# A change to a kernel

A Trainium2 kernel in raw Bass. Each change is traced through the code before it is run; then its result is given, and at the end why.

## The inputs

From the reference program:

~~~python
D_MODEL = 1024
BATCH = 1
SEQ = 512
DEPTH = 1
DEC_BATCH = 8
DEC_SEQ = 4
PAST_LEN = 512
PAGE_SIZE = 128
MIX_WIDTH = D_MODEL
HG_HEADS = 4
HG_DIM = (MIX_WIDTH // 2) // HG_HEADS
HG_WIDTH = HG_HEADS * HG_DIM
HG_CHUNK = 32
MB_HEADS = 8
MB_DIM = (MIX_WIDTH - HG_WIDTH) // MB_HEADS
MB_WIDTH = MB_HEADS * MB_DIM
MB_BLOCK = 256
MB_TOPK = 3
MB_QBLK = 64
IN_WIDTHS = (HG_WIDTH, HG_WIDTH, HG_WIDTH, HG_WIDTH, MB_WIDTH, MB_WIDTH, MB_WIDTH)
IN_PROJ = sum(IN_WIDTHS)
MEM_LEN = 256
XA_HEADS = 4
XA_DIM = D_MODEL // XA_HEADS
N_GROUPS = 4
EXP_PER_GROUP = 8
N_EXPERTS = N_GROUPS * EXP_PER_GROUP
EXP_TOPK = 2
D_EXPERT = D_MODEL
MOE_BLK = 128
RMS_EPS = 1e-6
kernel_name = 'hymba_hgrn2_moba_hmoe_step'
~~~

The reference program's inputs, by name, type and shape:

~~~text
x_prompt: float32 [1, 512, 1024]
x_sample: float32 [8, 4, 1024]
state_hgrn: float32 [1, 8, 4, 128, 128]
cache_moba_k: float32 [1, 40, 128, 8, 64]
cache_moba_v: float32 [1, 40, 128, 8, 64]
cache_mem_k: float32 [1, 8, 256, 4, 256]
cache_mem_v: float32 [1, 8, 256, 4, 256]
page_table: int32 [8, 4]
mem_prompt: float32 [1, 256, 1024]
g_mix: float32 [1, 1024]
w_in: float32 [1, 1024, 3584]
hg_lb: float32 [2, 512]
hg_norm: float32 [1, 128]
w_out: float32 [1, 1024, 1024]
g_cross: float32 [1, 1024]
g_mem: float32 [1, 1024]
w_xq: float32 [1, 1024, 1024]
w_xk: float32 [1, 1024, 1024]
w_xv: float32 [1, 1024, 1024]
w_xo: float32 [1, 1024, 1024]
g_ffn: float32 [1, 1024]
w_grp: float32 [1, 1024, 4]
b_grp: float32 [1, 4]
w_exp: float32 [1, 1024, 32]
b_exp: float32 [1, 32]
w1: float32 [1, 32, 1024, 1024]
w3: float32 [1, 32, 1024, 1024]
w2: float32 [1, 32, 1024, 1024]
g_final: float32 [1024]
~~~

## The kernel

This version passes the check below. Parts that the changes do not touch are left out, as marked.

~~~python
from contextlib import ExitStack
import numpy as np
import concourse.bass as bass
from concourse import mybir
F32 = mybir.dt.float32
U32 = mybir.dt.uint32
I32 = mybir.dt.int32
ACT = mybir.ActivationFunctionType
ALU = mybir.AluOpType
AX = mybir.AxisListType.X
P = 128
D = 1024
KC = D // P
SEQ = 512
NT = SEQ // P
NB, NQ = 8, 4
NS = NB * NQ
TOK = SEQ + NS
TILES = [(i, P) for i in range(NT)] + [(NT, NS)]
HG, HD = 4, 128
# ... lines 21 to 23 left out
PAGE, NPG, NPHYS = 128, 4, 40
PAST = NPG * PAGE
XH, XD, MEM = 4, 256, 256
MT = MEM // P
# ... lines 28 to 72 left out
OUTS = [("y_prompt", (1, SEQ, D)), ("y_sample", (NB, NQ, D)), ("hg_prompt", (1, 1, HG, HD, HD)),
        ("mk_prompt", (1, 1, SEQ, MB, MD)), ("mv_prompt", (1, 1, SEQ, MB, MD)),
        ("xk_prompt", (1, 1, MEM, XH, XD)), ("xv_prompt", (1, 1, MEM, XH, XD)),
# ... lines 76 to 86 stand in the diff
    def add(eng, *name):
        jobs.append((name, eng))
    def turned(what, tiles):
        for i, _ in tiles:
            add("A", what, i, 0)
            add("V", what, i, 1)
    def all_of(eng, what, numbers=range(5)):
        for n in numbers:
            add(eng, what, n)
# ... lines 96 to 120 stand in the diff
        if h < MB:
# ... lines 122 to 165 left out
    def summed(what, turn, samples):
        for i, _ in TILES:
            add("V", what, 0, i)
# ... lines 169 to 187 stand in the diff
        for c in range(5):
# ... lines 189 to 216 left out
class Banks:
# ... lines 218 to 227 left out
        self.filled = sem("psum_filled")
        self.emptied = {"A": sem("act_emptied"), "V": sem("dve_emptied")}
    def bank(self, *name):
        return self.psum[self.number[name] % RING]
    def wait_filled(self, eng, *name):
        eng.wait_ge(self.filled, self.number[name] + 1)
    def wait_emptied(self, eng, *name):
        who = self.jobs[self.number[name]][1]
        eng.wait_ge(self.emptied[who], self.rank[name] + 1)
# ... lines 237 to 242 left out
    def empties(self, ins, *name):
        ins.then_inc(self.emptied[self.jobs[self.number[name]][1]], 1)
class Steps:
    def __init__(self, sem):
        self.sem, self.n = sem, 0
# ... lines 248 to 253 left out
def step_kernel(nc, a):
    with ExitStack() as ctx:
        def sb(name, shape, dt=F32):
            return ctx.enter_context(nc.sbuf_tensor(name, shape, dt))
        def sem(name):
            return ctx.enter_context(nc.semaphore(name))
        ring = sb("ring", [P, 12, 2, D])
        r_x = sb("r_x", [P, 5 * D])
        r_h = sb("r_h", [P, KC * TOK])
        r_mix = sb("r_mix", [P, KC * TOK])
        r_c = sb("r_c", [P, 16 * TOK])
        gain = sb("gain", [P, D])
        ident = sb("ident", [P, P])
# ... lines 267 to 275 left out
        before = sb("before", [P, P])
# ... lines 277 to 299 left out
        tok_rows = nc.dram_tensor("tok_rows", [TOK, D], F32, kind="Internal").ap()
        out_rows = nc.dram_tensor("out_rows", [NBLK * CAP, D], F32, kind="Internal").ap()
        def part(buf, at, *shape):
            n = int(np.prod(shape))
            v = buf[:, at:at + n]
            if len(shape) == 1:
                return v
            names = "abcd"[:len(shape)]
            kw = {c: s for c, s in zip(names[1:], shape[1:])}
            return v.rearrange(f"p ({' '.join(names)}) -> p {' '.join(names)}", **kw)
        flat = ring[:, :, :, :].rearrange("p a b n -> p (a b n)")
        W0, KV, TAIL = 0, 8192, 16384
        wslot = [part(flat, W0 + 4096 * n, KC, 512) for n in range(2)]
        xr = part(r_x, 0, 5, D)
        hT = part(r_h, 0, KC, TOK)
        mixT = part(r_mix, 0, KC, TOK)
        hn = [part(r_c, D * n, D) for n in range(2)]
        qh = part(r_c, 0, HG, TOK)
        fk = part(r_c, 4 * TOK, HG, TOK)
        mqT = part(r_c, 8 * TOK, 4, TOK)
        mkT = part(r_c, 12 * TOK, 4, TOK)
        vh = part(flat, TAIL, 5, 512)
        gh = part(flat, TAIL + 2560, 5, 512)
        mv = part(flat, TAIL + 5120, NT, 512)
        kds = part(flat, TAIL + 7168, 512)
        mkn = part(r_mix, 0, 5, 512)
# ... lines 326 to 340 left out
        s0 = part(r_h, 0, NB, HG, HD)
        kdx = part(r_x, 0, NB, 512)
# ... lines 343 to 349 stand in the diff
        ptS = part(r_c, TOK, NPG, P)
        ptn = part(r_c, TOK + 512, P)
# ... lines 352 to 357 left out
        memkT = part(flat, TAIL + 6144, KC, MEM)
        qT = part(r_c, 0, KC, TOK)
# ... lines 360 to 366 stand in the diff
        xptS = part(r_mix, MEM, MT, P)
# ... lines 368 to 390 left out
        J = Banks(nc, psum, sem)
        x_in = [sem(f"x{i}_in") for i in range(5)]
        gain0_in, gain_in = sem("gain0_in"), sem("gain_in")
        const_in = sem("const_in")
        page_in = sem("pages_in")
# ... lines 396 to 404 stand in the diff
        rooted = sem("rooted")
        normed = sem("normed")
# ... lines 407 to 413 left out
        qx_done = sem("qx_done")
# ... lines 415 to 421 left out
        out_mk, out_mv, out_s, out_mem, out_s0 = (sem(f"out_{n}") for n in ("mk", "mv", "s", "mem", "s0"))
        rows_out = [sem(f"rows{n}_out") for n in range(2)]
# ... lines 424 to 438 left out
        CONSTS = [(ident, "c_ident"), (maskd, "c_maskd"), (masko, "c_masko"), (masks, "c_masks"),
# ... lines 440 to 447 left out
        def rows(i):
            return P if i < NT else NS
        def tok(i):
            return slice(P * i, P * i + rows(i))
# ... lines 452 to 462 stand in the diff
            return w_moe[m][e][256 * q:256 * (q + 1), :].rearrange("(a p) n -> p a n", p=P)
        def load_pages(eng, dst, pool_name, b, s):
            for j in range(NPG):
                page = eng.value_load(a["page_table"][b:b + 1, j:j + 1], min_val=0, max_val=NPHYS - 1)
                src = a[pool_name][0][bass.ds(page, 1)].rearrange("a r h d -> (a r) (h d)")
                eng.dma_start(dst[:, j, :], src).then_inc(s, 16)
        @block.sync
        def _(sp):
            for i in range(NT):
                sp.dma_start(xr[:, i, :], x_rows[:, i, :]).then_inc(x_in[i], 16)
                if i == 0:
                    sp.dma_start(gain[:, :], a["g_mix"].to_broadcast([P, D])).then_inc(gain0_in, 16)
            sp.dma_start(xr[0:NS, NT, :], x_samp).then_inc(x_in[NT], 16)
            def weights(tag):
                n = WPOS[tag]
                name, col, _ = WBLOCKS[n]
                if n >= 2:
                    J.wait_filled(sp, *last[WBLOCKS[n - 2][2]])
                src = a[name][0].rearrange("(k p) n -> p k n", p=P)[:, :, 512 * col:512 * (col + 1)]
                sp.dma_start(wslot[n % 2], src).then_inc(w_in[n % 2], 16)
            def value_pages(g):
                for b in range(4 * g, 4 * g + 4):
                    load_pages(sp, vbuf[b % 4], "cache_moba_v", b, v_in)
            def mem_values(g):
# ... lines 487 to 499 stand in the diff
            for tag in ("xq0", "xq1", "xo0", "xo1"):
                weights(tag)
            J.wait_filled(sp, "XOs", 0, 1)
            mem_values(1)
            J.wait_filled(sp, "XOs", 1, 1)
# ... lines 505 to 511 stand in the diff
            with sp.Fori(1, NE) as e:
                for r in range(12):
                    sp.wait_ge(w_used, 12 * e + (r - 11))
                    sp.dma_start(ring[:, r, :, :], moe_chunk(r, e)).then_inc(wm_in[r], 16)
            sp.wait_ge(routed, 1)
            n_ov = sp.value_load(ovi[0:1, 0:1], min_val=0, max_val=XBLK)
            with sp.If(n_ov > 0):
                with sp.Fori(0, XBLK // 2) as j:
                    with sp.If(2 * j < n_ov):
                        for u in range(2):
                            ex = sp.value_load(ovi[0:1, bass.ds(2 * j + (u + 1), 1)], min_val=0, max_val=NE - 1)
                            for r in range(12):
                                sp.wait_ge(w_used, 24 * j + (12 * (NE + u) + r - 11))
                                sp.dma_start(ring[:, r, :, :], moe_chunk(r, ex)).then_inc(wm_in[r], 16)
            for i, r in TILES:
                sp.wait_ge(normed, 18 + i)
                sp.dma_start(y_rows[:, i, :] if i < NT else y_samp, yg[i][0][0:r, :]).then_inc(fin_out, 16)
# ... lines 529 to 535 stand in the diff
            pool.dma_start(lbl[:, :, :], a["hg_lb"].rearrange("l (h k) -> k l h", k=HD),
                           allow_slow_non_contiguous=True).then_inc(const_in, 16)
            pool.dma_start(ghn[:, :], a["hg_norm"].to_broadcast([P, HD])).then_inc(const_in, 16)
# ... lines 539 to 541 left out
            pool.dma_start(out_rows[NE * CAP:, :].rearrange("(p r) (c d) -> p (r c) d", p=P, d=P),
                           zeros[:, :].unsqueeze(1).to_broadcast([P, n, P])).then_inc(zeros_out, 16)
            pool.wait_ge(normed, 5)
            pool.memset(part(r_x, 0, 2048), 0.0).then_inc(zeroed, 1)
            pool.memset(part(flat, KV + 7 * TOK + 3 * P, 3 * SEQ), 0.0).then_inc(zeroed, 1)
# ... lines 547 to 552 left out
            J.wait_filled(pool, "hgT", NT)
# ... lines 554 to 579 stand in the diff
            pool.dma_start(wr[:, :, NG:36], a["w_exp"][0].rearrange("(k p) n -> p k n", p=P)).then_inc(rtw_in, 16)
            pool.dma_start(rt["bias"][:, 0:NG], a["b_grp"].to_broadcast([P, NG])).then_inc(rtw_in, 16)
            pool.dma_start(rt["bias"][:, NG:36], a["b_exp"].to_broadcast([P, NE])).then_inc(rtw_in, 16)
            pool.wait_ge(normed, 17)
            pool.dma_start(gain[:, :], a["g_final"].to_broadcast([P, D])).then_inc(gain_in, 16)
            pool.wait_ge(routed, 1)
            pool.wait_ge(rows_out[0], 48)
            pool.wait_ge(rows_out[1], 32)
# ... lines 588 to 607 left out
        def _(act):
# ... lines 609 to 615 left out
            def norm_root(n, src):
                r = src.shape[0]
                rstd_root(n, src, D, hn[n % 2][0:r, :])
            def evac(out, *name, view=None):
                J.wait_filled(act, *name)
                src = J.bank(*name)
# ... lines 622 to 634 stand in the diff
                s = J.bank("hf", c)
# ... lines 636 to 641 left out
            for c in range(5):
                J.wait_filled(act, "hq", c)
                if c >= 2:
                    J.wait_emptied(act, "hq", c - 2)
                n = SEQ if c < 4 else 128
# ... lines 647 to 655 stand in the diff
                act.activation(hgt["tb"], hgt["ta"], ACT.Exp).then_inc(hga, 1)
# ... lines 657 to 661 left out
                act.activation(hgt["dec"], hgt["dec"], ACT.Exp).then_inc(hga, 1)
# ... lines 663 to 683 stand in the diff
                s = J.bank("mq", c)
                if c < 4:
                    ins = act.activation(mqT[:, c, 0:SEQ], s, ACT.Copy, scale=MD ** -0.5)
                else:
# ... lines 688 to 695 stand in the diff
                else:
# ... lines 697 to 711 stand in the diff
                    ins = act.activation(gh[:, i, :], J.bank("hg", i), ACT.Exp, scale=-1.0)
                else:
                    for n in range(4):
# ... lines 715 to 720 stand in the diff
                evac(kds[0:NS, HD * h:HD * (h + 1)], "kds", h, view=lambda s: s[0:NS, 0:HD])
# ... lines 722 to 732 left out
            def turn_heads(i):
                evac(mixT[:, 0:HG, tok(i)], "hgT", i,
                     view=lambda s: s.rearrange("p (h t) -> p h t", h=HG)[:, :, 0:rows(i)])
# ... lines 736 to 770 left out
            for n in range(4):
                dst = (memk, memv)[n // 2]
# ... lines 773 to 808 left out
# ... lines 809 to 824 stand in the diff
# ... lines 825 to 877 left out
# ... lines 878 to 896 stand in the diff
            act.activation(rt["ex"], rt["ex"], ACT.Exp).then_inc(r_exp, 1)
            def pair(j):
                first = isinstance(j, int)
                act.wait_ge(xt_full, j + 1)
                act.activation(xT[:, 4:8, :], psum[1].rearrange("p (k t) -> p k t", k=4), ACT.Copy).then_inc(xt_free, 1)
# ... lines 902 to 938 left out
        def _(dve):
            st = Steps(v_step)
            def v(ins):
                st.did(ins)
                st.settle(dve)
            def evac(out, *name, view=None):
                J.wait_filled(dve, *name)
                src = J.bank(*name)
                J.empties(dve.tensor_copy(out, view(src) if view else src), *name)
# ... lines 948 to 955 left out
            def norm_scale(n, src, out):
                r = src.shape[0]
                dve.wait_ge(rooted, n + 1)
# ... lines 959 to 968 stand in the diff
# ... lines 969 to 982 left out
# ... lines 983 to 995 stand in the diff
# ... lines 996 to 1016 left out
                st.did(dve.tensor_tensor(cut(t["dec"], CH, 0, SEQ), b32[:, :, CH - 1:CH].to_broadcast([P, NCH, CH]),
                                         b32, ALU.subtract))
# ... lines 1019 to 1024 stand in the diff
# ... lines 1025 to 1034 left out
            def weights_inside(h):
                J.wait_filled(dve, "attd", h)
                J.empties(dve.copy_predicated(att[:, h, :], maskd[:, :].bitcast(U32), J.bank("attd", h)), "attd", h)
                J.wait_filled(dve, "atto", h)
                J.wait_emptied(dve, "attd", h)
                s = J.bank("atto", h)
                a4 = att[:, h, :].rearrange("p (c j u) -> p j c u", j=CH // SUB, u=SUB)
                for j in range(3):
                    st.did(dve.copy_predicated(a4[:, j + 1], masko[:, P * j:P * (j + 1)].bitcast(U32)
                                               .rearrange("p (c u) -> p c u", u=SUB),
                                               s[:, P * j:P * (j + 1)].rearrange("p (c u) -> p c u", u=SUB)))
                J.empties(dve.copy_predicated(atts[0:NS, NS * h:NS * (h + 1)],
                                              masks[:, 0:NS].bitcast(U32), s[0:NS, 3 * P:3 * P + NS]), "atto", h)
            def gated(i):
# ... lines 1049 to 1054 left out
                    ins = dve.tensor_tensor(g, J.bank("hg", i)[0:r, :], g, ALU.mult)
# ... lines 1056 to 1058 left out
                        ins = dve.tensor_tensor(g[:, c], J.bank("hg", i)[NS * n:NS * (n + 1), 0:P], g[:, c], ALU.mult)
                J.empties(ins, "hg", i)
# ... lines 1061 to 1073 stand in the diff
                    J.wait_filled(dve, "o", (n - 5) // 4)
                if n:
                    J.wait_emptied(dve, "U", n - 1)
                for h in range(HG):
                    u = J.bank("U", n)[:, HD * h:HD * (h + 1)]
                    dst = state[:, (n + 1) % 6, h, :]
# ... lines 1080 to 1206 left out
            def add_rows(tag, half, i):
# ... lines 1208 to 1211 left out
                else:
                    for n in range(4):
# ... lines 1214 to 1243 stand in the diff
            dve.wait_ge(gain_in, 32)
# ... lines 1245 to 1311 left out
            mem_keys_turned(7)
# ... lines 1313 to 1320 stand in the diff
                J.wait_filled(dve, "logit", i)
                J.empties(dve.tensor_tensor(lg[0:r, i, :], rt["bias"][0:r, :], J.bank("logit", i)[0:r, 0:36], ALU.add),
                          "logit", i)
            dve.wait_ge(gain_in, 48)
# ... lines 1325 to 1328 left out
            J.wait_emptied(dve, "logit", NT)
# ... lines 1330 to 1473 left out
        def _(pe):
            def turn(what, i, n, ready):
                r = rows(i)
                pe.wait_ge(normed, ready)
                for half in range(2):
                    J.wait_free(pe, what, i, half)
                    s = J.bank(what, i, half)
                    for k in range(4):
                        ins = pe.transpose(s[:, P * k:P * k + r], hn[n % 2][0:r, P * (4 * half + k):P * (4 * half + k + 1)],
                                           ident[0:r, 0:r])
                    J.fills(ins, what, i, half)
            def weights(tag):
                n = WPOS[tag]
                pe.wait_ge(w_in[n % 2], 16 * (n // 2 + 1))
                return wslot[n % 2]
# ... lines 1489 to 1494 left out
            def features_out(what, *key, chunks=range(5)):
                w = weights(what if not key else f"xq{key[0]}")
                for c in chunks:
                    if c == 0:
                        J.wait_free(pe, what, *key, "rows")
                        J.fills(quarters(J.bank(what, *key, "rows"), NT, w, hT), what, *key, "rows")
                    J.wait_free(pe, what, *key, c)
                    s = J.bank(what, *key, c)
                    if c < 4:
                        for k in range(KC):
                            ins = pe.matmul(s, w[:, k, P * c:P * (c + 1)], hT[:, k, 0:SEQ], start=(k == 0), stop=(k == KC - 1))
                    else:
                        J.wait_emptied(pe, what, *key, "rows")
                        ins = pe.transpose(s[:, 0:P], srows[:, :], ident[:, :])
                    J.fills(ins, what, *key, c)
            def rows_of(name, i, w, lhs):
                J.wait_free(pe, *name)
                if i == NT:
                    J.fills(quarters(J.bank(*name), i, w, lhs), *name)
                    return
                for k in range(KC):
                    ins = pe.matmul(J.bank(*name), lhs[:, k, tok(i)], w[:, k, :], start=(k == 0), stop=(k == KC - 1))
                J.fills(ins, *name)
            def weights_inside(h):
# ... lines 1519 to 1526 left out
                for j in range(3):
                    for i in range(NT):
                        c = slice(P * j + NS * i, P * j + NS * (i + 1))
                        pe.matmul(s[:, c], kb[j][:, tok(i)], hgt["qo"][:, c], start=True, stop=True)
# ... lines 1531 to 1548 stand in the diff
                s = J.bank("mkT", c)
                for n in range(4):
                    if c < 4:
                        ins = pe.transpose(s[:, P * n:P * (n + 1)], mkn[:, n, P * c:P * (c + 1)], ident[:, :])
# ... lines 1553 to 1571 stand in the diff
                for i in range(NT):
# ... lines 1573 to 1664 left out
            for n in range(4):
# ... lines 1666 to 1671 left out
                if n == 1:
                    for c in range(4):
# ... lines 1674 to 1676 left out
                        for m in range(4):
                            k, i = 2 * c + m // 2, m % 2
# ... lines 1679 to 1689 stand in the diff
                if b0 == 4:
                    pe.wait_ge(sc_free, 1)
                J.wait_emptied(pe, "KT", b0 + 1, 2)
                J.wait_emptied(pe, "KT", b0 + 1, 3)
# ... lines 1694 to 1752 left out
            sample_out(1)
# ... lines 1754 to 1780 stand in the diff
                J.wait_emptied(pe, "xq", 1, c)
            J.wait_emptied(pe, "memKT", 2)
            J.wait_emptied(pe, "memKT", 3)
            for h in range(XH + 1):
# ... lines 1785 to 1792 left out
                if h:
# ... lines 1794 to 1801 left out
                    for c in range(2):
                        J.wait_free(pe, "XOT", g, c)
                        for k in range(MT):
                            ins = pe.matmul(J.bank("XOT", g, c), memv[:, k, P * (2 * g + c):P * (2 * g + c + 1)], xpt[g % 2][:, k, :],
# ... lines 1806 to 1817 stand in the diff
# ... lines 1818 to 1820 left out
                J.wait_emptied(pe, "XKT", b0 + 1, 2)
                J.wait_emptied(pe, "XKT", b0 + 1, 3)
# ... lines 1823 to 1868 left out
# ... lines 1869 to 1876 stand in the diff
                J.wait_emptied(pe, "h3T", i, 1)
                for k in range(KC):
                    ins = pe.matmul(J.bank("logit", i)[0:rows(i), 0:36], hT[:, k, tok(i)], wr[:, k, :], start=(k == 0), stop=(k == KC - 1))
                J.fills(ins, "logit", i)
# ... lines 1881 to 1973 left out
~~~

## The check

Each version is built for the chip and then run in the instruction-level simulator with its race detector on. The run must end, and the outputs must be finite and agree with the reference within bounds. A version can fail by a data race, a semaphore race, a deadlock, NaN or inf, wrong values, a read of memory that it has not written, or a refusal by the build. The simulator fills memory that was never written with NaN and refuses most reads of bytes that still belong to an earlier tile. The race detector takes semaphore waits and drains, with what follows from them, as order. Queue order serves between TensorE's matmuls and transposes, except in the row-tile case below; on another engine it does not order a compute instruction's write after an earlier compute instruction's read, whatever the distance. It also counts as data races, when nothing orders them, two engines on one PSUM bank and 32-partition quadrant, reads included; two matmuls from different row tiles of one tiling mode into one bank and quadrant; and two Pool instructions in which different Q7 cores both read or both write the same 16 partitions, the cores being counted from each operand's start partition. A wait on an engine's compute instruction covers its earlier compute instructions. Most reads of SBUF or PSUM bytes last written under another tensor's name are refused, padding included.

## Change 1, to the kernel above

~~~diff
--- before.py
+++ after.py
@@ -76,11 +76,12 @@
         ("hg_sample", (1, NB, HG, HD, HD)), ("mk_sample", (1, NB, NQ, MB, MD)),
         ("mv_sample", (1, NB, NQ, MB, MD))]
 IN = {"hq": 0, "hf": 1, "hi": 2, "hg": 3, "mq": 4, "mk": 5, "mv": 6}
-WBLOCKS = [("w_in", IN[n], n) for n in ("hf", "hq", "mk", "mq", "mv", "hi", "hg")] + \
+WBLOCKS = [("w_in", IN[n], n) for n in ("mk", "hf", "hq", "mq", "mv", "hi", "hg")] + \
           [("w_xk", 0, "xk0"), ("w_xk", 1, "xk1"), ("w_xv", 0, "xv0"), ("w_xv", 1, "xv1"),
            ("w_out", 0, "o0"), ("w_out", 1, "o1"), ("w_xq", 0, "xq0"), ("w_xq", 1, "xq1"),
            ("w_xo", 0, "xo0"), ("w_xo", 1, "xo1")]
 WPOS = {n: i for i, (_, _, n) in enumerate(WBLOCKS)}
+LAST_HALF = [NT] + list(range(NT))
 RING = 6
 def plan_jobs():
     jobs = []
@@ -96,25 +97,26 @@
     def weights_inside(h):
         add("V", "attd", h)
         add("V", "atto", h)
-    turned("hT", TILES)
+    for i, _ in TILES:
+        turned("hT", TILES[i:i + 1])
+        if i:
+            add("A", "mk", i - 1)
+    add("A", "mk", NT)
     add("A", "hf", "rows")
     all_of("A", "hf")
     add("A", "hq", "rows")
     all_of("V", "hq")
-    all_of("A", "mk")
     add("A", "mq", "rows")
-    all_of("A", "mq", [0])
+    all_of("A", "mq")
+    all_of("A", "mkT")
     weights_inside(0)
-    all_of("A", "mq", [1, 2, 3, 4])
-    all_of("A", "mkT")
+    all_of("A", "mv")
     weights_inside(1)
-    all_of("A", "mv")
-    all_of("A", "hi", [0])
+    all_of("A", "hi")
     weights_inside(2)
-    all_of("A", "hi", [1, 2, 3, 4])
-    all_of("V", "hg", [0])
+    all_of("V", "hg", [0, 1, 2])
     weights_inside(3)
-    all_of("V", "hg", [1, 2, 3, 4])
+    all_of("V", "hg", [3, 4])
     all_of("A", "kdn", range(HG))
     all_of("A", "kds", range(HG))
     def moba_step(h):
@@ -169,19 +171,19 @@
             if i == 0:
                 for name in samples:
                     add("V", *name)
-        for i, _ in TILES:
+        for n, i in enumerate(LAST_HALF):
             add("V", what, 1, i)
-            if i >= 2:
-                turned(turn, TILES[i - 2:i - 1])
-            if what == "x2" and i == NT:
-                add("V", "logit", 0)
-                add("V", "logit", 1)
-        for i in (NT - 1, NT):
-            turned(turn, TILES[i:i + 1])
-            if what == "x2":
-                add("V", "logit", i - 1)
-        if what == "x2":
-            add("V", "logit", NT)
+            if n >= 2:
+                turned(turn, [(LAST_HALF[n - 2], 0)])
+        logit = [("logit", i) for i in LAST_HALF] if what == "x2" else []
+        for name in logit[:2]:
+            add("V", *name)
+        for n in (NT - 1, NT):
+            turned(turn, [(LAST_HALF[n], 0)])
+            for name in logit[n - 1:n]:
+                add("V", *name)
+        for name in logit[NT:]:
+            add("V", *name)
     summed("x1", "h2T", [("OsT", 1)])
     for half in range(2):
         add("A", "xq", half, "rows")
@@ -343,7 +345,7 @@
         qx = part(r_x, 4096, HG, NB * NS)
         pb = [[part(flat, KV + 512 * (4 * n + i), SEQ) for i in range(NT)] for n in range(2)]
         pt = [part(flat, KV + 4096 + 2048 * n, NT, SEQ) for n in range(2)]
-        kbuf = [part(r_x, 2048 * n, NPG, 512) for n in range(2)]
+        kbuf = [part(r_x, 0, NPG, 512), part(r_x, 2048, NPG, 512), part(r_c, 8 * TOK, NPG, 512)]
         vbuf = [part(flat, KV + 2048 * n, NPG, 512) for n in range(4)]
         kT = [part(r_h, 2048 * n, 4, PAST) for n in range(2)]
         sx = part(r_c, 0, PAST + NS)
@@ -360,7 +362,7 @@
         oT = part(r_c, 8 * TOK, KC, TOK)
         xp = [part(r_mix, 1024 * n, NT, MEM) for n in range(2)]
         xpt = [part(r_mix, 2048 + 1024 * n, MT, SEQ) for n in range(2)]
-        xkbuf = [part(flat, TAIL + 2048 * n, MT, D) for n in range(2)]
+        xkbuf = [part(flat, TAIL + 2048 * n, MT, D) for n in range(3)]
         xvbuf = [part(flat, KV + 2048 * n, MT, D) for n in range(4)]
         xkT = [part(r_h, 2048 * n, KC, MEM) for n in range(2)]
         xsx = part(r_mix, 0, MEM)
@@ -396,9 +398,9 @@
         w_in = [sem(f"wslot{n}_in") for n in range(2)]
         mem_in = sem("mem_in")
         s0_in = sem("s0_in")
-        k_in = [sem(f"k{n}_in") for n in range(2)]
+        k_in = [sem(f"k{n}_in") for n in range(3)]
         v_in = sem("v_in")
-        xk_in = [sem(f"xk{n}_in") for n in range(2)]
+        xk_in = [sem(f"xk{n}_in") for n in range(3)]
         xv_in = sem("xv_in")
         xr_in = sem("xr_in")
         rtw_in = sem("router_weights_in")
@@ -452,11 +454,11 @@
         last = {"hf": ("hf", 4), "hq": ("hq", 4), "mk": ("mk", 4), "mq": ("mq", 4), "mv": ("mv", 4),
                 "hi": ("hi", 4), "hg": ("hg", 4)}
         for n in range(2):
-            last[f"o{n}"] = ("x1", n, 4)
+            last[f"o{n}"] = ("x1", n, (NT, LAST_HALF[-1])[n])
             last[f"xk{n}"] = ("mem", n, 1)
             last[f"xv{n}"] = ("mem", 2 + n, 1)
             last[f"xq{n}"] = ("xq", n, 4)
-            last[f"xo{n}"] = ("x2", n, 4)
+            last[f"xo{n}"] = ("x2", n, (NT, LAST_HALF[-1])[n])
         w_moe = [a["w1"][0], a["w3"][0], a["w2"][0]]
         def moe_chunk(r, e):
             m, q = (r % 2, r // 2) if r < 8 else (2, r - 8)
@@ -487,13 +489,25 @@
                 for b in range(4 * g, 4 * g + 4):
                     sp.dma_start(xvbuf[b % 4], a["cache_mem_v"][0][b].rearrange("(m p) h d -> p m (h d)", p=P))\
                         .then_inc(xv_in, 16)
-            for tag in ("hf", "hq", "mk", "mq", "mv", "hi", "hg", "xk0", "xk1"):
+            def key_pages(b):
+                load_pages(sp, kbuf[b % 3], "cache_moba_k", b, k_in[b % 3])
+            for tag in ("mk", "hf", "hq", "mq", "mv", "hi", "hg", "xk0", "xk1"):
                 weights(tag)
             J.wait_filled(sp, "OT", 3)
             value_pages(0)
+            J.wait_emptied(sp, "Us", NB - 1)
+            key_pages(0)
+            key_pages(1)
+            sp.wait_ge(qx_done, 1)
+            key_pages(2)
             for tag in ("xv0", "xv1", "o0", "o1"):
                 weights(tag)
+            for b in range(3, 7):
+                J.wait_filled(sp, "KT", b - 3, 3)
+                key_pages(b)
             J.wait_filled(sp, "Os", 0)
+            J.wait_filled(sp, "KT", 4, 3)
+            key_pages(7)
             value_pages(1)
             J.wait_filled(sp, "Os", 1)
             mem_values(0)
@@ -505,7 +519,7 @@
             for r in range(4, 12):
                 sp.dma_start(ring[:, r, :, :], moe_chunk(r, 0)).then_inc(wm_in[r], 16)
             for half in range(2):
-                J.wait_filled(sp, "x2", half, NT)
+                J.wait_filled(sp, *last[f"xo{half}"])
                 slot = WPOS[f"xo{half}"] % 2
                 for r in (2 * slot, 2 * slot + 1):
                     sp.dma_start(ring[:, r, :, :], moe_chunk(r, 0)).then_inc(wm_in[r], 16)
@@ -529,7 +543,9 @@
             sp.wait_ge(fin_out, 80)
         @block.gpsimd
         def _(pool):
-            for buf, name in CONSTS[:8] + CONSTS[8:]:
+            for n, (buf, name) in enumerate(CONSTS):
+                if n == 1:
+                    pool.wait_ge(x_in[NT], 16)
                 full = buf[:, :] if len(buf.shape) == 2 else buf[:, :, :].rearrange("p a b -> p (a b)")
                 q = page_in if name == "c_ident" else const_in
                 pool.dma_start(full, a[name]).then_inc(q, 16)
@@ -554,26 +570,22 @@
             pool.dma_start(gain[:, :], a["g_mem"].to_broadcast([P, D])).then_inc(gain_in, 16)
             J.wait_emptied(pool, "Us", NB - 1)
             pool.dma_start(a["hg_sample"][0].rearrange("b h k v -> k b h v"), s0).then_inc(out_s0, 16)
-            for b in range(2):
-                load_pages(pool, kbuf[b], "cache_moba_k", b, k_in[b])
             pool.wait_ge(normed, 7)
             pool.dma_start(gain[:, :], a["g_cross"].to_broadcast([P, D])).then_inc(gain_in, 16)
-            for b in range(2, NB):
-                J.wait_filled(pool, "KT", b - 2, 3)
-                load_pages(pool, kbuf[b % 2], "cache_moba_k", b, k_in[b % 2])
             J.wait_filled(pool, "KT", NB - 1, 3)
             pool.dma_start(xr[:, 0:NT, :], x_rows).then_inc(xr_in, 16)
             pool.dma_start(xr[0:NS, NT, :], x_samp).then_inc(xr_in, 16)
             J.wait_filled(pool, "mem", 3, 1)
             pool.wait_ge(out_mem, 32)
             for b in range(NB):
-                if b >= 2:
-                    if b == 2:
-                        pool.wait_ge(normed, 12)
-                        pool.dma_start(gain[:, :], a["g_ffn"].to_broadcast([P, D])).then_inc(gain_in, 16)
-                    J.wait_filled(pool, "XKT", b - 2, 3)
-                pool.dma_start(xkbuf[b % 2], a["cache_mem_k"][0][b].rearrange("(m p) h d -> p m (h d)", p=P))\
-                    .then_inc(xk_in[b % 2], 16)
+                if b == 2:
+                    pool.wait_ge(normed, 12)
+                    pool.dma_start(gain[:, :], a["g_ffn"].to_broadcast([P, D])).then_inc(gain_in, 16)
+                    J.wait_filled(pool, "XOT", XH - 1, 1)
+                if b >= 3:
+                    J.wait_filled(pool, "XKT", b - 3, 3)
+                pool.dma_start(xkbuf[b % 3], a["cache_mem_k"][0][b].rearrange("(m p) h d -> p m (h d)", p=P))\
+                    .then_inc(xk_in[b % 3], 16)
             J.wait_filled(pool, "XOsT", 1, 1)
             wr = rt["wr"].rearrange("p (k n) -> p k n", k=KC)
             pool.dma_start(wr[:, :, 0:NG], a["w_grp"][0].rearrange("(k p) n -> p k n", p=P)).then_inc(rtw_in, 16)
@@ -622,13 +634,32 @@
                 J.empties(act.activation(out, view(src) if view else src, ACT.Copy), *name)
             def sample_rows(*what):
                 evac(srows[:, :], *what, "rows", view=lambda s: s[:, 0:P])
+            def turned(what, i):
+                evac(hT[:, 0:4, tok(i)], what, i, 0,
+                     view=lambda s: s.rearrange("p (k t) -> p k t", k=4)[:, :, 0:rows(i)])
+            def rows_evac(dst, what, i):
+                if i < NT:
+                    evac(dst, what, i)
+                    return
+                J.wait_filled(act, what, i)
+                for n in range(4):
+                    ins = act.activation(dst[0:NS, P * n:P * (n + 1)], J.bank(what, i)[NS * n:NS * (n + 1), 0:P], ACT.Copy)
+                J.empties(ins, what, i)
             for i, r in TILES:
                 act.wait_ge(x_in[i], 16)
                 if i >= 2:
                     J.wait_filled(act, "hT", i - 2, 1)
                 norm_root(i, xr[0:r, i, :])
-                evac(hT[:, 0:4, tok(i)], "hT", i, 0,
-                     view=lambda s, r=r: s.rearrange("p (k t) -> p k t", k=4)[:, :, 0:r])
+                if i:
+                    turned("hT", i - 1)
+                if i >= 2:
+                    rows_evac(mkn[:, i - 2, :], "mk", i - 2)
+            turned("hT", NT)
+            for i in (NT - 1, NT):
+                rows_evac(mkn[:, i, :], "mk", i)
+            J.wait_emptied(act, "mk", NT)
+            act.dma_start(a["mk_prompt"][0, 0].rearrange("(i p) h d -> p i (h d)", p=P), mkn[:, 0:NT, :]).then_inc(out_mk, 16)
+            act.dma_start(a["mk_sample"][0].rearrange("b t h d -> (b t) (h d)"), mkn[0:NS, NT, :]).then_inc(out_mk, 16)
             sample_rows("hf")
             for c in range(5):
                 J.wait_filled(act, "hf", c)
@@ -647,9 +678,10 @@
                 act.activation(qtmp[c % 2][:, 0:n], J.bank("hq", c)[:, 0:n], ACT.Exp, scale=-1.0).then_inc(exped, 1)
             act.wait_ge(hgd, 1)
             act.activation(lb[:, :], lb[:, :], ACT.Exp).then_inc(hga, 1)
-            def head_exps(h):
+            def head_log(h):
                 act.wait_ge(hgd, 2 * h + 2)
                 act.activation(hgt["lf"], fk[:, h, :], ACT.Ln).then_inc(hga, 1)
+            def head_exps(h):
                 act.wait_ge(hgd, 2 * h + 3)
                 b3 = hgt["b"][:, 0:SEQ].rearrange("p (c t) -> p c t", t=CH)
                 bs = hgt["b"][:, SEQ:TOK].rearrange("p (c t) -> p c t", t=NQ)
@@ -663,21 +695,6 @@
                 act.activation(dl[:, h, 0:NCH], b3[:, :, CH - 1], ACT.Exp).then_inc(hga, 1)
                 act.activation(dl[:, h, NCH:NCH + NB], bs[:, :, NQ - 1], ACT.Exp).then_inc(hga, 1)
                 act.activation(hgt["lf"], hgt["b"], ACT.Exp).then_inc(hga, 1)
-            def rows_evac(dst, what, i):
-                if i < NT:
-                    evac(dst, what, i)
-                    return
-                J.wait_filled(act, what, i)
-                for n in range(4):
-                    ins = act.activation(dst[0:NS, P * n:P * (n + 1)], J.bank(what, i)[NS * n:NS * (n + 1), 0:P], ACT.Copy)
-                J.empties(ins, what, i)
-            for i, r in TILES:
-                rows_evac(mkn[:, i, :], "mk", i)
-                if i == 1:
-                    head_exps(0)
-            J.wait_emptied(act, "mk", NT)
-            act.dma_start(a["mk_prompt"][0, 0].rearrange("(i p) h d -> p i (h d)", p=P), mkn[:, 0:NT, :]).then_inc(out_mk, 16)
-            act.dma_start(a["mk_sample"][0].rearrange("b t h d -> (b t) (h d)"), mkn[0:NS, NT, :]).then_inc(out_mk, 16)
             sample_rows("mq")
             for c in range(5):
                 J.wait_filled(act, "mq", c)
@@ -688,8 +705,10 @@
                     ins = act.activation(mqT[:, :, SEQ:TOK], s[:, 0:128].rearrange("p (c t) -> p c t", c=4),
                                          ACT.Copy, scale=MD ** -0.5)
                 J.empties(ins, "mq", c)
+                if c == 1:
+                    head_log(0)
                 if c == 2:
-                    head_exps(1)
+                    head_exps(0)
             for c in range(5):
                 if c < 4:
                     evac(mkT[:, c, 0:SEQ], "mkT", c)
@@ -697,15 +716,19 @@
                     evac(mkT[:, :, SEQ:TOK], "mkT", c, view=lambda s: s[:, 0:128].rearrange("p (c t) -> p c t", c=4))
             for i, r in TILES:
                 rows_evac(mv[:, i, :] if i < NT else mvs, "mv", i)
+                if i == 0:
+                    head_log(1)
                 if i == 1:
-                    head_exps(2)
+                    head_exps(1)
             J.wait_emptied(act, "mv", NT)
             act.dma_start(a["mv_prompt"][0, 0].rearrange("(i p) h d -> p i (h d)", p=P), mv).then_inc(out_mv, 16)
             act.dma_start(a["mv_sample"][0].rearrange("b t h d -> (b t) (h d)"), mvs[:, :]).then_inc(out_mv, 16)
             for i, r in TILES:
                 rows_evac(vh[:, i, :], "hi", i)
-                if i == 2:
-                    head_exps(3)
+                if i == 0:
+                    head_log(2)
+                if i == 1:
+                    head_exps(2)
             for i, r in TILES:
                 J.wait_filled(act, "hg", i)
                 if i < NT:
@@ -715,6 +738,10 @@
                         ins = act.activation(gh[0:NS, i, P * n:P * (n + 1)], J.bank("hg", i)[NS * n:NS * (n + 1), 0:P],
                                              ACT.Exp, scale=-1.0)
                 ins.then_inc(exped, 1)
+                if i == 0:
+                    head_log(3)
+                if i == 1:
+                    head_exps(3)
             for h in range(HG):
                 evac(kdn[:, :, h, :], "kdn", h, view=lambda s: s.rearrange("p (i k) -> p i k", i=NT))
             for h in range(HG):
@@ -809,16 +836,13 @@
             sample_exps(1)
             sample_probs(1)
             sample_out(1)
-            def turned(what, i):
-                evac(hT[:, 0:4, tok(i)], what, i, 0,
-                     view=lambda s: s.rearrange("p (k t) -> p k t", k=4)[:, :, 0:rows(i)])
-            for i, r in TILES:
-                if i >= 2:
-                    turned("h2T", i - 2)
-                    J.wait_filled(act, "h2T", i - 2, 1)
+            for n, i in enumerate(LAST_HALF):
+                if n >= 2:
+                    turned("h2T", LAST_HALF[n - 2])
+                    J.wait_filled(act, "h2T", LAST_HALF[n - 2], 1)
                 J.wait_emptied(act, "x1", 1, i)
-                norm_root(7 + i, xr[0:r, i, :])
-            for i in range(3, 5):
+                norm_root(7 + n, xr[0:rows(i), i, :])
+            for i in LAST_HALF[3:]:
                 turned("h2T", i)
             def scaled_q(half, c):
                 J.wait_filled(act, "xq", half, c)
@@ -878,19 +902,20 @@
             mem_exps(1)
             mem_probs(1)
             mem_out(1)
-            def stored_and_turned(i):
-                act.wait_ge(normed, 13 + i)
-                act.dma_start(tok_rows[P * i:P * i + rows(i), :], hn[i % 2][0:rows(i), :]).then_inc(rows_out[i % 2], 16)
+            def stored_and_turned(n):
+                i = LAST_HALF[n]
+                act.wait_ge(normed, 13 + n)
+                act.dma_start(tok_rows[P * i:P * i + rows(i), :], hn[n % 2][0:rows(i), :]).then_inc(rows_out[n % 2], 16)
                 turned("h3T", i)
-            for i, r in TILES:
-                if i >= 2:
-                    stored_and_turned(i - 2)
-                    J.wait_filled(act, "h3T", i - 2, 1)
-                    act.wait_ge(rows_out[i % 2], 16 * (i // 2))
+            for n, i in enumerate(LAST_HALF):
+                if n >= 2:
+                    stored_and_turned(n - 2)
+                    J.wait_filled(act, "h3T", LAST_HALF[n - 2], 1)
+                    act.wait_ge(rows_out[n % 2], 16 * (n // 2))
                 J.wait_emptied(act, "x2", 1, i)
-                norm_root(12 + i, xr[0:r, i, :])
-            for i in range(3, 5):
-                stored_and_turned(i)
+                norm_root(12 + n, xr[0:rows(i), i, :])
+            for n in range(3, 5):
+                stored_and_turned(n)
             act.wait_ge(r_exp_in, 1)
             act.activation(rt["ge"], rt["ge"], ACT.Exp).then_inc(r_exp, 1)
             act.wait_ge(r_exp_in, 2)
@@ -959,10 +984,15 @@
                 y = refined(y0[0:r, n:n + 1], ss[0:r, n:n + 1], D, [nt[0:r, k, n:n + 1] for k in range(3)], 1)
                 dve.scalar_tensor_tensor(out=out, in0=src, scalar=y, in1=gain[0:r, :], op0=ALU.mult, op1=ALU.mult)\
                     .then_inc(normed, 1)
+            def turned(what, i):
+                evac(hT[:, 4:8, tok(i)], what, i, 1,
+                     view=lambda s: s.rearrange("p (k t) -> p k t", k=4)[:, :, 0:rows(i)])
             dve.wait_ge(gain0_in, 16)
             for i, r in TILES:
                 norm_scale(i, xr[0:r, i, :], hn[i % 2][0:r, :])
-                evac(hT[:, 4:8, tok(i)], "hT", i, 1, view=lambda s, r=r: s.rearrange("p (k t) -> p k t", k=4)[:, :, 0:r])
+                if i:
+                    turned("hT", i - 1)
+            turned("hT", NT)
             dve.wait_ge(const_in, NCONST)
             dve.tensor_tensor(lb[:, :], lbl[:, 1, :], lbl[:, 0, :], ALU.subtract).then_inc(hgd, 1)
             for c in range(5):
@@ -983,13 +1013,13 @@
             v(dve.reciprocal(lb[:, :], lb[:, :]))
             v(dve.tensor_scalar(omlb[:, :], lb[:, :], -1.0, 1.0, ALU.mult, ALU.add))
             J.wait_emptied(dve, "hf", 4)
-            allf = fk.rearrange("p h t -> p (h t)")
-            v(dve.tensor_scalar(allf, allf, 1.0, None, ALU.add))
-            v(dve.reciprocal(allf, allf))
             dve.wait_ge(zeroed, 3)
             t = hgt
             def cut(x, size, lo, hi):
                 return x[:, lo:hi].rearrange("p (c t) -> p c t", t=size)
+            def gate_share(h):
+                v(dve.tensor_scalar(fk[:, h, :], fk[:, h, :], 1.0, None, ALU.add))
+                v(dve.reciprocal(fk[:, h, :], fk[:, h, :]))
             def decayed(h):
                 f = fk[:, h, :]
                 dve.tensor_scalar(f, f, omlb[:, h:h + 1], lb[:, h:h + 1], ALU.mult, ALU.add).then_inc(hgd, 1)
@@ -1019,6 +1049,8 @@
                 bs = cut(t["b"], NQ, SEQ, TOK)
                 dve.tensor_tensor(cut(t["dec"], NQ, SEQ, TOK), bs[:, :, NQ - 1:NQ].to_broadcast([P, NB, NQ]),
                                   bs, ALU.subtract).then_inc(hgd, 1)
+                if h == HG - 1:
+                    gated(0)
                 q, k = qh[:, h, :], fk[:, h, :]
                 dve.wait_ge(hga, 11 * h + 12)
                 st.did(dve.tensor_tensor(t["qd"], q, t["tb"], ALU.mult))
@@ -1061,13 +1093,17 @@
                 J.wait_emptied(dve, "hg", i)
                 g3 = g.rearrange("p (h v) -> p h v", h=HG)
                 st.did(dve.tensor_tensor(g3, g3, ghn[0:r, :].unsqueeze(1).to_broadcast([r, HG, HD]), ALU.mult))
+            gate_share(0)
             for h in range(HG):
                 decayed(h)
-                if h == HG - 1:
-                    gated(0)
+                if h < HG - 1:
+                    gate_share(h + 1)
+                else:
+                    gated(1)
+                    gated(2)
                 weights_inside(h)
-            for i in range(1, 5):
-                gated(i)
+            gated(3)
+            gated(4)
             def new_state(n):
                 J.wait_filled(dve, "U", n)
                 if n >= 5:
@@ -1214,30 +1250,28 @@
                         c = slice(P * n, P * (n + 1))
                         ins = dve.tensor_tensor(x[:, c], x[:, c], J.bank(tag, half, i)[NS * n:NS * (n + 1), 0:P], ALU.add)
                 J.empties(ins, tag, half, i)
-            def summed(what, turned, n0, meanwhile, logit=None):
-                def norm(i):
-                    norm_scale(n0 + i, xr[0:rows(i), i, :], hn[(n0 + i) % 2][0:rows(i), :])
-                def turn(i):
-                    evac(hT[:, 4:8, tok(i)], turned, i, 1,
-                         view=lambda s: s.rearrange("p (k t) -> p k t", k=4)[:, :, 0:rows(i)])
+            def summed(what, turn, n0, meanwhile, logit=None):
+                def norm(n):
+                    i = LAST_HALF[n]
+                    norm_scale(n0 + n, xr[0:rows(i), i, :], hn[(n0 + n) % 2][0:rows(i), :])
                 for i, _ in TILES:
                     add_rows(what, 0, i)
                     if i == 0:
                         meanwhile()
-                for i, _ in TILES:
+                for n, i in enumerate(LAST_HALF):
                     add_rows(what, 1, i)
-                    if i:
-                        norm(i - 1)
-                    if i >= 2:
-                        turn(i - 2)
+                    if n:
+                        norm(n - 1)
+                    if n >= 2:
+                        turned(turn, LAST_HALF[n - 2])
                 norm(NT)
                 if logit:
                     logit(0)
                     logit(1)
-                for i in (NT - 1, NT):
-                    turn(i)
+                for n in (NT - 1, NT):
+                    turned(turn, LAST_HALF[n])
                     if logit:
-                        logit(i - 1)
+                        logit(n - 1)
                 if logit:
                     logit(NT)
             dve.wait_ge(xr_in, 32)
@@ -1313,8 +1347,9 @@
             mem_probs(1)
             mem_out(1)
             lg = rt["lg"].rearrange("p (i n) -> p i n", n=36)
-            def logit(i):
-                if i == 0:
+            def logit(n):
+                i = LAST_HALF[n]
+                if n == 0:
                     dve.wait_ge(rtw_in, 64)
                     v(dve.memset(lg, 0.0))
                 r = rows(i)
@@ -1531,18 +1566,21 @@
                 ins = pe.matmul(s[0:NS, 3 * P:3 * P + NS], hgt["kd"][:, SEQ:TOK], hgt["qd"][:, SEQ:TOK], start=True, stop=True)
                 J.fills(ins, "atto", h)
             pe.wait_ge(page_in, 16)
+            w = wslot[WPOS["mk"] % 2]
+            def key_rows(i):
+                J.wait_emptied(pe, "hT", i, 0)
+                J.wait_emptied(pe, "hT", i, 1)
+                if i == 0:
+                    weights("mk")
+                rows_of(("mk", i), i, w, hT)
             for i, r in TILES:
                 turn("hT", i, i, i + 1)
-            J.wait_emptied(pe, "hT", NT, 0)
-            J.wait_emptied(pe, "hT", NT, 1)
+                if i:
+                    key_rows(i - 1)
+            key_rows(NT)
             features_out("hf")
             features_out("hq")
-            w = weights("mk")
-            for i, r in TILES:
-                rows_of(("mk", i), i, w, hT)
-            features_out("mq", chunks=[0])
-            weights_inside(0)
-            features_out("mq", chunks=[1, 2, 3, 4])
+            features_out("mq")
             J.wait_emptied(pe, "mk", NT)
             for c in range(5):
                 J.wait_free(pe, "mkT", c)
@@ -1553,19 +1591,19 @@
                     else:
                         ins = pe.transpose(s[:, NS * n:NS * (n + 1)], mkn[0:NS, NT, P * n:P * (n + 1)], ident[0:NS, 0:NS])
                 J.fills(ins, "mkT", c)
-            weights_inside(1)
+            weights_inside(0)
             w = weights("mv")
             for i, r in TILES:
                 rows_of(("mv", i), i, w, hT)
+            weights_inside(1)
             w = weights("hi")
-            rows_of(("hi", 0), 0, w, hT)
+            for i, r in TILES:
+                rows_of(("hi", i), i, w, hT)
             weights_inside(2)
-            for i in range(1, 5):
-                rows_of(("hi", i), i, w, hT)
             w = weights("hg")
-            rows_of(("hg", 0), 0, w, hT)
-            weights_inside(3)
-            for i in range(1, 5):
+            for i, r in TILES:
+                if i == 3:
+                    weights_inside(3)
                 rows_of(("hg", i), i, w, hT)
             for h in range(HG):
                 J.wait_free(pe, "kdn", h)
@@ -1679,11 +1717,11 @@
                             ins = pe.transpose(J.bank("memKT", c)[:, P * m:P * (m + 1)], memk[:, i, P * k:P * (k + 1)], ident[:, :])
                         J.fills(ins, "memKT", c)
             def keys_turned(b):
-                pe.wait_ge(k_in[b % 2], 16 * NPG * (b // 2 + 1))
+                pe.wait_ge(k_in[b % 3], 16 * NPG * (b // 3 + 1))
                 for c in range(4):
                     J.wait_free(pe, "KT", b, c)
                     for j in range(NPG):
-                        ins = pe.transpose(J.bank("KT", b, c)[:, P * j:P * (j + 1)], kbuf[b % 2][:, j, P * c:P * (c + 1)],
+                        ins = pe.transpose(J.bank("KT", b, c)[:, P * j:P * (j + 1)], kbuf[b % 3][:, j, P * c:P * (c + 1)],
                                            ident[:, :])
                     J.fills(ins, "KT", b, c)
             def scores(b0):
@@ -1754,27 +1792,27 @@
             def summed(what, wtag, lhs, turned, n0, meanwhile, samples, logit=None):
                 for half in range(2):
                     w = weights(f"{wtag}{half}")
-                    for i, r in TILES:
+                    for n, i in enumerate(LAST_HALF if half else range(NT + 1)):
                         if i == NT and half == 0:
                             J.wait_emptied(pe, *samples)
                         rows_of((what, half, i), i, w, lhs)
                         if i == 0 and half == 0:
                             meanwhile()
-                        if half and i >= 2:
-                            turn(turned, i - 2, n0 + i - 2, n0 + i - 1)
+                        if half and n >= 2:
+                            turn(turned, LAST_HALF[n - 2], n0 + n - 2, n0 + n - 1)
                 if logit:
                     logit(0)
                     logit(1)
-                for i in range(NT - 1, NT + 1):
-                    turn(turned, i, n0 + i, n0 + i + 1)
+                for n in (NT - 1, NT):
+                    turn(turned, LAST_HALF[n], n0 + n, n0 + n + 1)
                     if logit:
-                        logit(i - 1)
+                        logit(n - 1)
                 if logit:
                     logit(NT)
             J.wait_emptied(pe, "OsT", 0)
             summed("x1", "o", mixT, "h2T", 7, lambda: out_turned(1), ("OsT", 1))
-            J.wait_emptied(pe, "h2T", NT, 0)
-            J.wait_emptied(pe, "h2T", NT, 1)
+            J.wait_emptied(pe, "h2T", LAST_HALF[-1], 0)
+            J.wait_emptied(pe, "h2T", LAST_HALF[-1], 1)
             for half in range(2):
                 features_out("xq", half)
             for c in range(5):
@@ -1806,12 +1844,12 @@
                                             start=(k == 0), stop=(k == MT - 1))
                         J.fills(ins, "XOT", g, c)
             def mem_keys_turned(b):
-                pe.wait_ge(xk_in[b % 2], 16 * (b // 2 + 1))
+                pe.wait_ge(xk_in[b % 3], 16 * (b // 3 + 1))
                 for c in range(4):
                     J.wait_free(pe, "XKT", b, c)
                     for n in range(4):
                         k, i = 2 * c + n // 2, n % 2
-                        ins = pe.transpose(J.bank("XKT", b, c)[:, P * n:P * (n + 1)], xkbuf[b % 2][:, i, P * k:P * (k + 1)], ident[:, :])
+                        ins = pe.transpose(J.bank("XKT", b, c)[:, P * n:P * (n + 1)], xkbuf[b % 3][:, i, P * k:P * (k + 1)], ident[:, :])
                     J.fills(ins, "XKT", b, c)
             def mem_scores(b0):
                 if b0 == 0:
@@ -1869,8 +1907,9 @@
             mem_probs_turned(1)
             mem_out(1)
             wr = rt["wr"].rearrange("p (k n) -> p k n", k=KC)
-            def logit(i):
-                if i == 0:
+            def logit(n):
+                i = LAST_HALF[n]
+                if n == 0:
                     pe.wait_ge(rtw_in, 64)
                 J.wait_free(pe, "logit", i)
                 J.wait_emptied(pe, "h3T", i, 0)
~~~

### Trace

1. Hunks in order.
 - WBLOCKS puts "mk" first, and LAST_HALF = [4,0,1,2,3] is new.
 - plan_jobs interleaves hT with mk, regroups mq/mkT/mv/hi/hg around `weights_inside`, and reorders the second half of `summed` and its logits.
 - kbuf and xkbuf gain a third slot (r_c at 8*TOK, flat at TAIL+4096). k_in and xk_in become three semaphores each.
 - `last` for o/xo follows the new order.
 - Key pages move from Pool to SP. Pool's constants after the first wait for x_in[NT].
 - ACT, DVE and PE loops follow the new plan: `head_log` is split off, `gate_share` works per head, and norms and turns are indexed by n with i = LAST_HALF[n].

2. Weight slots. mk 0, hf 1, hq 2, mq 3, mv 4, hi 5, hg 6, xk0 7. hq reuses slot 0 after `("mk", 4)` is filled, and PE has met w_in[0] >= 16 by then. The next level is 32 for n=2, so each level has one meaning.

3. Does the opening deadlock on the six banks? Jobs: hT0 = 0,1; hT1 = 2,3; mk0 = 4; hT2 = 5,6; mk1 = 7; hT3 = 8,9; mk2 = 10; hT4 = 11,12; mk3 = 13; mk4 = 14. PE runs turn 0, turn 1, key_rows 0, turn 2 and so on, the same order. ACT empties hT0, hT1, mk0, hT2, mk1, hT3, mk2, hT4, mk3, mk4, which matches the A ranks. Middle: hT4 half 0 (job 11) needs job 5, emptied by ACT at i=3. Its norm_root(4) comes after mk1, which PE filled before turn 3. DVE scales i before it turns i-1. No cycle appears.

4. hn reuse there: `J.wait_filled(act, "hT", i - 2, 1)` precedes norm_root(i), so PE has finished reading that slot. mkn is now written before the hq phase. Whether qtmp shares r_mix with it lies in left-out lines.

5. Head pipeline. hga keeps one log plus ten exps per head, so `11 * h + 12` holds. Head 0: ACT logs after mq 1, with hgd 2 from decayed(0), which does not need PE's mkT. Head 1: head_log(1) after mv 0 needs decayed(1), behind DVE `weights_inside(0)`, which PE issues before mv. Head 3: hg0's exp, then head_log(3); DVE raises hgd 9, runs gated(0), then waits hga 45. ACT reaches it after hg1, and PE fills hg1 before weights_inside(3). DVE empties hg 0,1,2, attd3, atto3, hg 3,4, equal to the plan. `gate_share(h + 1)` settles through `v` before decayed(h+1) touches that head.

6. Key pages. Pages b=0,3,6 use k_in[0] at levels 64, 128, 192. Page 3 is issued after KT(0,3), so PE has passed 64 and read kbuf[0]. kbuf[2] covers r_c 4352 to 6400, inside mqT. SP first waits OT 3, Us and `qx_done`, which fits the last mqT reads, though the writer of qx is not printed. Page 3 also follows o1, which waits mem(3,1); PE's mem loop stands before keys_turned, so that does not block. Page 7 follows Os 0; whether PE turns KT 7 before Os 0 is in left-out lines.

7. xkbuf[2] ends at TAIL+6144, where memkT begins. Slot 2 waits for XOT(3,1), the last printed memv reader. Reuse waits XKT(b-3,3), and levels are 16*(b//3+1). Nothing open is visible.

8. The second halves. PE order: rows 4,0,1 with turn 4, 2 with turn 0, 3 with turn 1, then turns 2 and 3. The plan and ACT agree. norm index n0+n, slot parity and `normed` levels agree. rows_out gets three stores on slot 0 (48) and two on slot 1 (32), as Pool waits. PE's wait after x1 became `LAST_HALF[-1]`.

9. Which waits named NT as "the last tile"? `last[...]` and SP's x2 wait were updated. On DVE, after x2, an untouched line stands: `J.wait_emptied(dve, "logit", NT)`. The printed `dve.wait_ge(gain_in, 48)` precedes it; gain_in reaches 48 with g_ffn (g_mem 16, g_cross 32), so x2's summed, with its logit calls, falls between those two lines, in the left-out span.

10. Run the logits. `i = LAST_HALF[n]`: logit(0) is tile 4, logit(1) tile 0, then turned tile 2, logit(2) tile 1, turned tile 3, logit(3) tile 2, logit(4) tile 3. Each does `J.empties(dve.tensor_tensor(lg[0:r, i, :], ...), "logit", i)`. The rank of ("logit", 4) is now the lowest of the five, because `plan_jobs` adds `logit[:2]`, beginning with tile 4, first. wait_emptied waits for that rank + 1 only. Before the change tile 4 was last, and the wait covered every earlier write.

11. Does anything else order the last lg writes before the router reads lg? After logit tile 4 the other DVE waits that are printed are wait_filled on PE, for h3T banks and logit banks. PE's logit on tile 3 waits h3T(3,1) emptied, a DVE evacuation after the tile 1 addition, so transitively that covers tiles 4, 0 and 1. The adds of tile 2 and tile 3 come later: tile 2 is not covered by PE's tile-3 fill, and tile 3 by nothing printed. Queue position does not help. The Trainium skill's Vector engine page says the drain between two DVE operations does not make a same-engine read after write safe.

12. Could the router settle first? Its opening lines are left out. The kernel put this wait there for exactly that hand-over, and later settles would follow the first router operation. The top-k work on lg reads all five tiles at once (`lg` is memset whole, then filled per tile), so the tile 3 columns are read after an unordered write.

13. Weighing. The job order, rings and the new page slots close, apart from unseen aliases (qtmp, qx, KT 7). The stale `("logit", NT)` wait leaves the lg writes for tiles 2 and 3 unordered with the router's reads on DVE. The forecast is a data race on SBUF in the router's logits. A deadlock from SP's new page order is a less likely second.

Verdict before the run: it fails with a data race (chance of passing: 17 in 100).

### Result

The version passed the check.

## Why change 1 passed

A near version failed with a data race:

~~~text
RaceCondition: Single-core race (core 0)
READ(r_h) without proper synchronization with prior op WRITE(r_h) which is Activation instruction #276, but this READ is only synchronized with Activation instructions through #275.
Prior Instruction I-2315 : ACT Activation wait:S[psum_filled]>=246 out=[dt.float32@r_h_set+256:[[4352, 128], [544, 4], [1, 128]]] in=[dt.float32@psum_set+2560:[[4096, 128], [1, 512]], 0, 1, 0] func=ActivationFunctionType.Copy  update:S[act_emptied]++1
[cut]
~~~

From that version to this one:

~~~diff
--- before.py
+++ after.py
@@ -1812,6 +1812,6 @@
             J.wait_emptied(pe, "OsT", 0)
             summed("x1", "o", mixT, "h2T", 7, lambda: out_turned(1), ("OsT", 1))
-            J.wait_emptied(pe, "h2T", NT, 0)
-            J.wait_emptied(pe, "h2T", NT, 1)
+            J.wait_emptied(pe, "h2T", LAST_HALF[-1], 0)
+            J.wait_emptied(pe, "h2T", LAST_HALF[-1], 1)
             for half in range(2):
                 features_out("xq", half)
~~~

The second half of `summed` now turns tiles in the order `[4, 0, 1, 2, 3]`, so tile 4 comes first and tile 3 last. Next on PE, `features_out("xq", half)` reads `hT[:, k, 0:SEQ]` at c = 0, which is tiles 0 to 3. The lines that protect it are `J.wait_emptied(pe, "h2T", LAST_HALF[-1], 0)` and its half 1 twin. They name the last evacuation on ACT and on DVE, and a wait on an engine's compute instruction covers its earlier compute instructions (a rule of the check).

The near version waited on `NT`, tile 4. The message fits: the write starts at `r_h_set+256`, the first column of tile 2, from bank 5 (`psum_set+2560`), so it is likely `turned("h2T", 2)`. The cover through #275 is likely tile 3's `norm_root`, which PE had through `normed`. The bank waits reach no further: counting six jobs back, xq "rows" waits for h2T tile 1 half 0, and xq 0 for half 1. Tiles 2 and 3 stayed open. The message does not name the reading instruction.

The DVE line `J.wait_emptied(dve, "logit", NT)` still names the first logit tile. The run reported nothing there; the printed lines do not show what orders the later writes.

On a chip. No chip run of this version is shown, and a pass in the simulator leaves that open.

The trace in hindsight. Step 12 is the step that went wrong. "later settles would follow the first router operation" was assumed, though the first router operations are not printed and might settle before any read of `lg`. Steps 9 to 11 count correctly: the stale `NT` wait is real, and on the printed lines it covers less than it did before the change. What follows is an open question, not a fault, and step 13 made it the forecast. The passing run shows no race there. The deadlock named second is absent too, since the run ended.

Step 8 closed the deciding place in a sentence: "PE's wait after x1 became `LAST_HALF[-1]`". It never asked what the wait covers. `LAST_HALF[-1]` is 3, ACT ends with `for i in LAST_HALF[3:]` (tiles 2, 3), and DVE's last `turned(turn, LAST_HALF[n])` is tile 3, so every hT tile is covered.

To carry over. When a change reorders a loop over tiles, look up each wait that names the old last tile, and check that it now names the last one on each engine waited on. Where the consumer after such a wait is not printed, leave the doubt open instead of forecasting a failure.
